# A change to a kernel

A Trainium2 kernel in raw Bass. Each change is traced through the code before it is run; then its result is given, and at the end why.

## The inputs

From the reference program:

~~~python
D_MODEL = 1024
BATCH = 1
SEQ = 256
DEPTH = 1
GRID_W = 64
CTX_LEN = 256
RMS_EPS = 1e-6
SHORT_CONV = 3
D_HYENA = 512
HYENA_ORDER = 2
HYENA_EMB_BANDS = 16
HYENA_EMB_DIM = 1 + 2 * HYENA_EMB_BANDS
HYENA_FILTER_HIDDEN = 64
HYENA_DECAY_TARGET = 1e-2
HYENA_MIN_DECAY = math.log(HYENA_DECAY_TARGET) / 1.5
HYENA_MAX_DECAY = math.log(HYENA_DECAY_TARGET) / 0.3
MLSTM_HEADS = 4
MLSTM_HEAD_DIM = 128
D_MLSTM = MLSTM_HEADS * MLSTM_HEAD_DIM
MLSTM_CHUNK = 128
N_BRANCHES = 2
HY_COLS = (HYENA_ORDER + 1) * D_HYENA
ML_COLS = 4 * D_MLSTM
GATE_COLS = 4 * MLSTM_HEADS
MERGE_COLS = N_BRANCHES * D_MODEL
ML_START = HY_COLS
GATE_START = ML_START + ML_COLS
MERGE_START = GATE_START + GATE_COLS
D_IN_PROJ = MERGE_START + MERGE_COLS
N_EXPERTS = 16
EC_CAPACITY_FACTOR = 2
D_FF_EXPERT = 2 * D_MODEL
DEPTH_2 = 2
N_HEADS = 8
N_KV_HEADS = 2
HEAD_DIM = 64
GQA_GROUP = N_HEADS // N_KV_HEADS
ATTN_WIDTH = N_HEADS * HEAD_DIM
KV_WIDTH = N_KV_HEADS * HEAD_DIM
WINDOW = 128
def setup_inputs(seed=0):
    out = dict(first_inputs(seed))
    for name, value in second_inputs(seed + 1).items():
        if name != "x":
            out[name + "_2"] = value
    return out
def setup_inputs(seed=0):
    import zlib
    import numpy as np
    out = dict(_drawn_inputs(seed))
    spreads = {}
    factors = {'b_ada': 2.824,
     'norm_mix_g': 7.892,
     'norm_ffn_g': 39.789,
     'hy_f_b1': 8.0,
     'hy_f_b2': 6.321,
     'ml_norm_g': 200.0,
     'b_gate_2': 8.0,
     'attn_sink_2': 27.794,
     'ctx': 8.0,
     'c_ctx': 8.0,
     'b_in': 4.137,
     'ml_conv': 8.0}
    for name, (base, spread) in spreads.items():
        noise = np.random.default_rng([zlib.crc32(name.encode()), seed]).standard_normal(out[name].shape)
        drawn = base * np.exp(spread * noise) if base else spread * noise
        out[name] = __import__('jax').numpy.asarray(drawn.astype(out[name].dtype))
    for name, factor in factors.items():
        out[name] = (out[name] * factor).astype(out[name].dtype)
    return out
~~~

## The kernel

This version passes the check below. Parts that the changes do not touch are left out, as marked.

~~~python
from contextlib import ExitStack
import numpy as np
import concourse.bass as bass
from concourse import mybir
from concourse.alu_op_type import AluOpType as ALU
F32 = mybir.dt.float32
F32R = mybir.dt.float32r
U32 = mybir.dt.uint32
ACT = mybir.ActivationFunctionType
X = mybir.AxisListType.X
P = 128
D = 1024
KD = D // P
T = 256
TT = T // P
# ... lines 16 to 22 left out
NE = 16
CAP = 2 * T // NE
DFE = 2 * D
FT = 22
LAYERS = 2
POOLS = (2, 4, 8, 16)
EPS = 1e-6
QSCALE = P ** -0.5
BIG = 30000.0
RING = 8
SLOT = 2048
FIRST_SLOTS = 54
EXPERT_SLOTS = 24
LAYER_SLOTS = 88
N_SLOTS = FIRST_SLOTS + NE * EXPERT_SLOTS + LAYERS * LAYER_SLOTS
# ... lines 38 to 44 left out
PAIRS = RING // 2
LAYERS_AT = FIRST_SLOTS + NE * EXPERT_SLOTS
FIRST_RING = 6
ADA_SLOTS = (tuple(range(8)), tuple(range(13, 29, 2)), (36, 37, 39, 40, 41, 43, 44, 45))
FIRST_SPLIT = (8, 9, 10, 11) + tuple(range(12, 28, 2)) + tuple(range(28, 36)) + (38, 42) + tuple(range(46, FIRST_SLOTS))
def first_place(n):
    return n if n < RING else (n - RING) % FIRST_RING
def first_turn(n):
    return 0 if n < RING else 1 + (n - RING) // FIRST_RING
LAST_BANKS = (6, 4, 5, 6, 4)
HEAD_UNITS = ((25, 26), (27,), (28, 29), (30,))
# ... lines 56 to 61 stand in the diff
FFN_SLOTS = [("up", 0), ("up", 1)]
for _i in range(1, FT // 2):
    FFN_SLOTS += [("up", 2 * _i), ("up", 2 * _i + 1), ("down", _i - 1)]
FFN_SLOTS.append(("down", FT // 2 - 1))
FFN_AT = (0, 54)
MIX_AT = 33
# ... lines 68 to 71 left out
PLACE = {n: i for i, n in enumerate(IN_TURN)}
COLS, N_COLS = offsets(("c", 16), ("g_mix", 8), ("g_ffn", 8), ("b_hy", 12), ("b_q", 4), ("b_k", 4), ("b_o", 4),
                       ("b_merge", 16), ("hy_conv", 36), ("ml_conv", 24), ("skip", 8), ("ml_g", 4),
                       ("f_b1", 1), ("f_b2", 1), ("b_gate", 4), ("eps", 1), ("one", 1),
# ... lines 76 to 80 left out
class Link:
    def __init__(self, eng, sem, trip=None, per_trip=0):
        self.eng, self.sem, self.trip, self.per_trip, self.n = eng, sem, trip, per_trip, 0
    def __call__(self, ins):
        self.n += 1
        ins.then_inc(self.sem, 1)
        self.eng.wait_ge(self.sem, self.n if self.trip is None else self.trip * self.per_trip + self.n)
    def close(self):
        assert self.trip is None or self.n == self.per_trip, self.n
# ... lines 90 to 104 left out
def build(nc, d):
    with ExitStack() as ctx:
        def sb(name, shape, dt=F32):
            return ctx.enter_context(nc.sbuf_tensor(name, shape, dt))
        signals = {}
        def sig(name):
            if name not in signals:
                signals[name] = ctx.enter_context(nc.semaphore(name))
            return signals[name]
        with nc.sbuf_tensor("ring_lo", [P, RING, SLOT], F32R) as ring_lo:
            pass
        ring = sb("ring", [P, RING, SLOT])
        cols = sb("cols", [P, N_COLS])
        lcols = sb("lcols", [P, N_LCOLS])
        const = sb("const", [P, 2 * P + T])
        ident, ones, iota = const[:, 0:P], const[:, P:2 * P], const[:, 2 * P:]
        with nc.sbuf_tensor("x_r", [P, SLOT], F32R) as x_r:
            pass
        x_tok = sb("x_tok", [P, TT, D])
        with nc.sbuf_tensor("area_nr", [P, 4096], F32R) as area_nr:
            pass
        area_n = sb("area_n", [P, 4096])
        with nc.sbuf_tensor("area_hr", [P, 4096], F32R) as area_hr:
            pass
        area_h = sb("area_h", [P, 4096])
        ada_rows = sb("ada_rows", [P, 3, 512])
        ada_cols = sb("ada_cols", [P, 2, 48])
        mod1 = sb("mod1", [P, 2, KD])
        mod2 = sb("mod2", [P, KD])
        stat = sb("stat", [P, 3, 4])
        silu_c = sb("silu_c", [P, KD, 32])
        vbias = sb("vbias", [P, HYC])
        wrouter = sb("wrouter", [P, KD, NE])
        topi = sb("topi", [P, NE * 2], U32)
        fin_rows = sb("fin_rows", [P, D])
        spare = sb("spare", [P, 2 * SLOT])
        sb("to_line", [P, 24])
        with ExitStack() as first:
            def early(name, n, dt=F32):
                return first.enter_context(nc.sbuf_tensor(name, [P, n], dt))
            tables = early("tables", N_TABS)
            spectra = early("spectra", ORDERS * 2 * TT * HYC)
            with nc.sbuf_tensor("hy_r", [P, 8 * T], F32R) as hy_r:
                pass
            hy_a = early("hy_a", 8 * T)
            k_area = early("k_area", H * 2 * T)
            q_area = early("q_area", H * T)
            tail = early("tail", EXTRA - N_TABS - 4 * TT * HYC - 8 * T - 3 * H * T)
        with nc.sbuf_tensor("ring_b", [P, RING, SLOT], F32) as ring_b:
            pass
        with nc.sbuf_tensor("w_hi", [P, SPLITS, SLOT], F32R) as w_hi:
            pass
        w_area = sb("w_area", [P, SPLITS * SLOT])
        u_both = sb("u_both", [P, KD, 2, T], F32R)
# ... lines 159 to 161 left out
        hid_hi = sb("hid_hi", [P, 4, T], F32R)
        hid_lo = sb("hid_lo", [P, 4, T], F32R)
        with nc.sbuf_tensor("att_r", [P, 4096], F32R) as att_r:
            pass
        att_area = sb("att_area", [P, 4096])
# ... lines 167 to 170 left out
        tabs2 = sb("tabs2", [P, N_TABS2])
        with nc.sbuf_tensor("expert_area", [P, 2560], F32) as expert_area:
            pass
        mixer_area = sb("mixer_area", [P, 2560])
        ps = ctx.enter_context(nc.psum_tensor("ps", [P, 8, 512], F32))
        def bank(i):
            return ps[:, i, :]
        def col(name, i=0, n=1, rows=P):
            return cols[0:rows, COLS[name] + i:COLS[name] + i + n]
        def lcol(name, i=0, n=1):
            return lcols[:, LCOLS[name] + i:LCOLS[name] + i + n]
        xn = area_n[:, 0:2048].rearrange("p (t d) -> p t d", t=TT)
# ... lines 183 to 185 left out
        xT = [area_hr[:, i * SLOT:(i + 1) * SLOT].rearrange("p (k t) -> p k t", k=KD) for i in range(2)]
        cT = [v[:, 0:SLOT].rearrange("p (k t) -> p k t", k=KD) for v in (hy_r, scan_r)]
        y_r = [v[:, 0:SLOT].rearrange("p (i t) -> p i t", i=8) for v in (area_hr, scan_r)]
# ... lines 189 to 246 left out
        scat = r.take(T)
# ... lines 248 to 255 left out
        igcols = r.take(2, NE)
        xe = r.take(KD, CAP)
        grow2 = area_n[:, 3072:4096]
        moe = ps[:, 0:4, :].rearrange("p (t b) n -> p t (b n)", t=TT)
        grow = expert_area[:, 1024:1024 + D]
        r = Region(expert_area, 0, 2560)
        sa = r.take(512)
        hid_e = r.take(512)
        hTe = r.take(4, P)
        ye = r.take(D)
        sq = expert_area[:, 0:D]
        norm_row = area_n[:, 2048:3072]
# ... lines 268 to 311 left out
        def _(sp):
# ... lines 313 to 316 left out
            sp.dma_start(hy_a[:, D:D + 2 * TT * P], d["tabs_half"]).then_inc(sig("half_loaded"), 16)
            sp.dma_start(x_tok[:, :, :], d["x"]).then_inc(sig("x_loaded"), 16)
# ... lines 319 to 324 left out
            def load(pair, n):
                half = (ring, ring_b)[pair // PAIRS]
                s = pair % PAIRS * 2
                sp.dma_start(half[:, s:s + 2, :].rearrange("p s n -> p (s n)"),
                             d["stream"][n]).then_inc(sig(f"pair_loaded{pair}"), 16)
            kept = [d["experts"][KEPT_EXPERT * EXPERT_SLOTS // 4 + i] for i in range(2)]
            for i in range(PAIRS):
                load(i, i)
            for i in range((FIRST_SLOTS - RING) // 2):
                if i == 3:
                    sp.dma_start(spare[:, :], kept[1][:, SLOT:3 * SLOT]).then_inc(sig("kept_loaded"), 16)
                sp.wait_ge(sig("slot_used"), 2 * i + (2 if i < 3 else 4))
                if 2 * i + 4 == FIRST_SPLIT[21] + 2:
                    sp.dma_start(x_tok[:, :, :], d["x"]).then_inc(sig("x_loaded"), 16)
                load(i % 3, PAIRS + i)
            sp.wait_ge(sig("z_done"), ORDERS)
            def load_four(q, n):
                half = (ring_b, ring)[q // 2]
                s = q % 2 * 4
                sp.dma_start(half[:, s:s + 4, :].rearrange("p s n -> p (s n)"),
                             d["experts"][n]).then_inc(sig(f"quad_loaded{q}"), 16)
            def load_two(q, part, loaded):
                s = (q - 2) * 4 + part * 2
                sp.dma_start(ring[:, s:s + 2, :].rearrange("p s n -> p (s n)"),
                             d["experts"][q][:, part * 2 * SLOT:(part + 1) * 2 * SLOT]).then_inc(loaded, 16)
            for q in range(2):
                load_four(q, q)
            sp.dma_start(lcols[:, 0:512], kept[0][:, SLOT + 5120:SLOT + 5632]).then_inc(sig("kept_loaded"), 16)
            sp.dma_start(vbias[:, :], kept[0][:, SLOT + 5632:]).then_inc(sig("kept_loaded"), 16)
            sp.wait_ge(sig("slot_used"), FIRST_SLOTS - 4)
            load_two(3, 0, sig("pair_loaded2"))
            sp.wait_ge(sig("slot_used"), FIRST_SLOTS - 2)
            load_two(2, 0, sig("pair_loaded0"))
            sp.wait_ge(sig("slot_used"), FIRST_SLOTS)
            load_two(2, 1, sig("quad_loaded2"))
            load_two(3, 1, sig("quad_loaded3"))
            sp.wait_ge(sig("x1_ready"), 3)
            sp.dma_start(tabs2[:, 0:2560], kept[0][:, SLOT:SLOT + 2560]).then_inc(sig("kept_loaded"), 16)
            sp.wait_ge(sig("grow_ps"), 2)
            sp.dma_start(ada_rows[:, :, :].rearrange("p r n -> p (r n)"),
                         kept[0][:, SLOT + 2560:SLOT + 4096]).then_inc(sig("kept_loaded"), 16)
            sp.wait_ge(sig("logits_ps"), 1)
            sp.dma_start(area_h[:, 768:1792], kept[0][:, SLOT + 4096:SLOT + 5120]).then_inc(sig("kept_loaded"), 16)
            sp.wait_ge(sig("top_ps"), 1)
            sp.dma_start(x_tok[:, :, :].rearrange("p t n -> p (t n)"), kept[1][:, 0:SLOT]).then_inc(sig("kept_loaded"), 16)
            kept_rev = KEPT_EXPERT * EXPERT_SLOTS // (2 * RING)
            def next_four(rev, q):
                sp.wait_ge(sig("slot_used"), rev * (2 * RING) + (FIRST_SLOTS - 2 * RING + 4 * q + 4))
                load_four(q, rev * QUADS + q)
            for s in range(4):
                sp.wait_ge(sig("slot_used"), FIRST_SLOTS + s + 1)
                sp.dma_start(ring_b[:, s, :], d["experts"][QUADS][:, s * SLOT:(s + 1) * SLOT]).then_inc(
                    sig("quad_loaded0") if s == 3 else sig("kept_loaded"), 16)
            for q in range(1, QUADS):
                next_four(1, q)
            with sp.Fori(2, kept_rev) as rev:
                for q in range(QUADS):
                    next_four(rev, q)
            sp.wait_ge(sig("slot_used"), kept_rev * (2 * RING) + (FIRST_SLOTS - 2 * RING + 4))
            sp.dma_start(ring_b[:, 0, :], kept[0][:, 0:SLOT]).then_inc(sig("quad_loaded0"), 16)
            sp.wait_ge(sig("slot_used"), kept_rev * (2 * RING) + (FIRST_SLOTS - 2 * RING + 8))
# ... lines 386 to 395 stand in the diff
            for t in range(TT):
                sp.wait_ge(sig("out_ready"), t + 1)
                sp.dma_start(d["out"][:, t, :], x_tok[:, t, :]).then_inc(sig("stored"), 16)
            sp.wait_ge(sig("stored"), TT * 16)
        @block.scalar
        def _(act):
            A = nc.scalar
            step = Link(act, sig("act_step"))
            def root_mean_square(step, src, scratch, at, ready, source=None, before=0):
                if source is not None:
                    A.activation(stat[:, 2, 0:1], col("eps"), ACT.Sqrt)
                for t in range(TT):
                    if source is not None:
                        act.wait_ge(source, before + t + 1)
                    step(A.activation(scratch, src[:, t, :], ACT.Square, accum_out=stat[:, at, t:t + 1]))
                    A.activation(stat[:, at, 2 + t:3 + t], stat[:, at, t:t + 1], ACT.Sqrt, scale=1.0 / D,
                                 bias=col("eps")).then_inc(ready, 1)
# ... lines 413 to 416 left out
            for n, h in enumerate((hid1, hid2)):
# ... lines 418 to 422 left out
            A.activation(w3_minus, w3_minus, ACT.Copy, scale=-1.0).then_inc(sig("hid_ready"), 1)
            act.wait_ge(sig("x_loaded"), 16)
            root_mean_square(step, x_tok, sq1, 0, sig("rms_ready"))
            act.wait_ge(sig("ctx_loaded"), 16)
            act.wait_ge(sig("rms_ready"), TT)
            root_mean_square(step, cn, sq1, 1, sig("rms_ready"))
# ... lines 429 to 435 left out
            def upper_first(i):
                n = FIRST_SPLIT[i]
                act.wait_ge(sig(f"pair_loaded{first_place(n) // 2}"), first_turn(n) * 16 + 16)
                if i == 0:
                    act.wait_ge(sig("norm_ready"), TT)
                elif i < 3:
                    act.wait_ge(sig("slot_used"), RING)
                else:
                    act.wait_ge(sig("slot_used"), FIRST_SPLIT[i - 3] + 1)
                A.copy(first_upper(i), ring[:, first_place(n), :]).then_inc(sig("first_hi"), 1)
# ... lines 446 to 448 left out
            for k in range(KD):
                act.wait_ge(sig("hT_ps"), k + 1)
                for i, out in enumerate((xT[0], cT[0])):
                    last = A.activation(out[:, k, :], bank(4 + (k + 1) % 4)[:, i * T:(i + 1) * T], ACT.Identity,
                                        scale=mod1[:, i, k:k + 1], bias=ada_cols[:, i, k:k + 1])
# ... lines 454 to 458 left out
            act.dma_start(fin_rows[:, :], d["fin_rows"][0]).then_inc(sig("fin_loaded"), 16)
# ... lines 460 to 462 left out
            def to_conv(c, bias, width):
# ... lines 464 to 466 left out
                A.activation(raw[:, c % 4, 0:width], b[:, 0:width], ACT.Identity,
                             bias=bias).then_inc(sig("unit_kept"), 1)
# ... lines 469 to 479 left out
            A.activation(lnb[0:H, :, :], lnb[0:H, :, :], ACT.Ln,
                         bias=col("one", rows=H)).then_inc(sig("softplus_ready"), 1)
# ... lines 482 to 485 left out
            A.activation(lnb[0:H, :, :], lnb[0:H, :, :], ACT.Exp, scale=-1.0).then_inc(sig("softplus_ready"), 1)
# ... lines 487 to 497 left out
            for h in range(H):
                b = unit_ready(21 + h)
                A.activation(oT[:, h, :], b[:, 0:T], ACT.Sigmoid, bias=col("b_o", h)).then_inc(sig("unit_kept"), 1)
# ... lines 501 to 505 left out
            def merge_gates(*units, of=ACT.Sigmoid):
                for n in units:
                    b, m = unit_ready(n), n - 25
                    A.activation(merge[:, m // 2, m % 2, :], b[:, 0:T], of,
                                 bias=col("b_merge", m)).then_inc(sig("unit_kept"), 1)
            for h in range(H):
                act.wait_ge(sig("gaps_ready"), h + 1)
                A.activation(ee, ee, ACT.Exp, scale=-1.0).then_inc(sig("decay_ready"), 1)
# ... lines 514 to 524 left out
            for o in range(ORDERS):
# ... lines 526 to 529 left out
                if o == 0:
                    merge_gates(31, of=ACT.Identity)
                    act.wait_ge(sig("hsum_ready"), 1)
                    A.activation(hstat, hstat, ACT.Sqrt, scale=1.0 / P, bias=col("eps")).then_inc(sig("hrms_ready"), 1)
# ... lines 534 to 538 left out
                else:
# ... lines 540 to 542 left out
                    act.wait_ge(sig("slot_used"), FIRST_SPLIT[21] + 1)
# ... lines 544 to 557 left out
            A.activation(stat[:, 2, 0:1], col("eps"), ACT.Sqrt)
            for t in range(TT):
                if t == 0:
                    act.wait_ge(sig("x1_ready"), 1)
                    step(A.activation(xn[:, t, :], x_tok[:, t, :], ACT.Square, accum_out=stat[:, 0, t:t + 1]))
                    offset = col("eps")
                else:
                    act.wait_ge(sig("x1_ready"), 2)
                    step(A.activation(xn[:, t, 0:512], x_tok[:, t, 0:512], ACT.Square, accum_out=stat[:, 2, 1:2]))
                    step(A.activation(stat[:, 2, 2:3], stat[:, 2, 1:2], ACT.Identity, scale=1.0 / D, bias=col("eps")))
                    act.wait_ge(sig("x1_ready"), 3)
                    step(A.activation(xn[:, t, 512:], x_tok[:, t, 512:], ACT.Square, accum_out=stat[:, 0, t:t + 1]))
                    offset = stat[:, 2, 2:3]
                A.activation(stat[:, 0, 2 + t:3 + t], stat[:, 0, t:t + 1], ACT.Sqrt, scale=1.0 / D,
                             bias=offset).then_inc(sig("rms_ready"), 1)
                if t == 1:
                    act.wait_ge(sig("grow_ps"), 2)
                    A.copy(grow2, ps[:, 2:4, :].rearrange("p b n -> p (b n)")).then_inc(sig("grow_ready"), 1)
                act.wait_ge(sig("h2T_ps"), t * 2 + 1)
                for k in range(4):
                    last = A.activation(h2T[:, k, t * P:(t + 1) * P], bank(4 + 2 * t)[:, k * P:(k + 1) * P],
                                        ACT.Identity, scale=mod2[:, k:k + 1], bias=ada_cols[:, 0, 24 + k:25 + k])
                last.then_inc(sig("h2T_ready"), 1)
            act.dma_start(norm_row, d["norm_rows"][0]).then_inc(sig("norm_row_loaded"), 16)
            act.wait_ge(sig("logits_ready"), 1)
            A.activation(aff, aff, ACT.Exp).then_inc(sig("exp_ready"), 1)
            with act.Fori(0, NE) as e:
                act.wait_ge(sig("a_ps"), e + 1)
# ... lines 586 to 592 stand in the diff
                elif n == ALONE[1]:
                    act.wait_ge(sig("slot_used"), base + ALONE[0] + 1)
                elif l == 0 and n in (0, 1, 2, 3):
                    act.wait_ge(sig("slot_used"), LAYERS_AT - RING)
                elif n == ALONE[0]:
                    act.wait_ge(sig("slot_used"), base - LAYER_SLOTS + ALONE[2] + 1)
                elif PLACE[n] >= SPLITS:
                    act.wait_ge(sig("slot_used"), base + IN_TURN[PLACE[n] - SPLITS] + 1)
                else:
                    act.wait_ge(sig("slot_used"), base - LAYER_SLOTS + IN_TURN[PLACE[n] - SPLITS] + 1)
                A.copy(upper_part(n), ring[:, n % RING, :]).then_inc(
                    sig("alone_hi_ready") if n in ALONE else sig("w_hi_ready"), 1)
            def upper_next(l, n):
                i = PLACE[n] + SPLITS
                if i < len(IN_TURN):
# ... lines 608 to 616 stand in the diff
                    at = l * 3 + n
                    if t == 0:
                        A.activation(stat[:, 2, 0:1], col("eps"), ACT.Sqrt)
                    act.wait_ge(sig("h_ready"), at * TT + t + 1)
                    step(A.activation(xn[:, t, :], x_tok[:, t, :], ACT.Square, accum_out=stat[:, 0, t:t + 1]))
                    A.activation(stat[:, 0, 2 + t:3 + t], stat[:, 0, t:t + 1], ACT.Sqrt, scale=1.0 / D,
                                 bias=col("eps")).then_inc(sig("rms2_ready"), 1)
                def upper_turned(n, t):
                    for b in range(2):
                        act.wait_ge(sig("uT_ps"), (l * 3 + n) * 4 + t * 2 + b + 1)
                        A.copy(u_hi[:, 4 * b:4 * b + 4, t * P:(t + 1) * P],
# ... lines 628 to 638 stand in the diff
                        upper_next(*before[0])
                        upper_turned(n, 0)
                        square(n, 1)
                        upper_turned(n, 1)
                    if n == 0:
                        act.dma_start(lcols[:, :], d["lcols"][l]).then_inc(sig("lcols_loaded"), 16)
                    if n == 0 or n == 2 and l + 1 < LAYERS:
                        act.dma_start(norm_row, d["norm_rows"][l * 3 + n + 1]).then_inc(sig("norm_row_loaded"), 16)
                    if before is None:
                        upper(0, 3)
                    else:
                        upper_next(*before[1])
                def ffn(f, before):
                    begin(2 * f, before)
                    at, base = FFN_AT[f], (l * 2 + f) * FT
                    for n, (kind, i) in enumerate(FFN_SLOTS[0:-2]):
# ... lines 655 to 669 left out
                        elif n >= 2:
                            upper_next(l, at + n)
                        if n == 28 and f == 0:
                            upper(l, ALONE[1])
                        elif n == 28 and l + 1 < LAYERS:
                            upper(l + 1, ALONE[0])
# ... lines 676 to 694 left out
                upper(l, MIX_AT + 7)
                def gate(k):
                    act.wait_ge(sig("gate_ps"), l * KD + k + 1)
                    for g in range(2):
                        last = A.activation(sgate[:, k, g, :], bank(6 + k % 2)[:, g * T:(g + 1) * T], ACT.Sigmoid,
                                            bias=lcol("b_gates", 8 * g + k))
# ... lines 701 to 709 left out
                def exponentials(t):
                    act.wait_ge(sig("max_ready"), l * TT + t + 1)
                    for h in range(8):
                        A.activation(att[:, t, h, :], att[:, t, h, :], ACT.Exp, bias=mst[:, t, 2, h:h + 1],
                                     accum_out=mst[:, t, 3, h:h + 1])
# ... lines 715 to 730 left out
                for g in range(4):
                    if g == 0:
                        act.wait_ge(sig("mixed_ps"), l + 1)
                    last = A.activation(mixT[:, 0, g, :], bank(2 + g // 2)[:, (g % 2) * T:(g % 2 + 1) * T], ACT.Copy,
                                        scale=lcol("pool_scale", g))
# ... lines 736 to 744 left out
                act.dma_start(norm_row, d["norm_rows"][l * 3 + 2]).then_inc(sig("norm_row_loaded"), 16)
# ... lines 746 to 751 left out
            act.dma_start(fin_rows[:, :], d["fin_rows"][1]).then_inc(sig("fin_loaded"), 16)
            root_mean_square(step, x_tok, xn[:, 0, :], 0, sig("rms_ready"), sig("h_ready"), LAYERS * 3 * TT)
        @block.vector
        def _(dve):
# ... lines 756 to 1031 left out
            def two_banks(b):
                return ps[:, b:b + 2, :].rearrange("p b n -> p (b n)")
            dve.wait_ge(sig("ada_cols_ready"), 3)
            step(V.scalar_tensor_tensor(mod2[:, :], ada_cols[:, 0, 32:40], 1.0, col("g_ffn", 0, 8),
# ... lines 1036 to 1040 left out
            def first_sum(t):
                dve.wait_ge(sig("mixed1_ps"), t + 1)
                step(V.tensor_tensor(gtmp[:, t, :], two_banks(4 + 2 * t), grow, ALU.mult))
                V.tensor_tensor(x_tok[:, t, :], x_tok[:, t, :], gtmp[:, t, :], ALU.add).then_inc(sig("x1_ready"), 1)
            def second_norm(t):
                dve.wait_ge(sig("rms_ready"), 2 * TT + t + 1)
                step(V.reciprocal(stat[:, 0, t:t + 1], stat[:, 0, 2 + t:3 + t]))
                V.tensor_scalar(xn[:, t, :], x_tok[:, t, :], stat[:, 0, t:t + 1], None,
# ... lines 1049 to 1059 left out
            for c in range(2):
                a = slice(c * 512, (c + 1) * 512)
                dve.wait_ge(sig("mixed1_ps"), 2 + c)
                step(V.tensor_tensor(gtmp[:, 1, a], bank(6 + c), grow[:, a], ALU.mult))
                V.tensor_tensor(x_tok[:, 1, a], x_tok[:, 1, a], gtmp[:, 1, a], ALU.add).then_inc(sig("x1_ready"), 1)
# ... lines 1065 to 1067 left out
            lg = ps[:, 4:8:2, 0:NE]
            step(V.tensor_reduce(esum, lg, X, ALU.max))
            V.tensor_tensor(aff, lg, esum.unsqueeze(2).broadcast_to([P, TT, NE]),
# ... lines 1071 to 1073 left out
            step(V.reciprocal(esum, esum))
            V.tensor_tensor(aff, aff, esum.unsqueeze(2).broadcast_to([P, TT, NE]),
                            ALU.mult).then_inc(sig("route_ready"), 1)
            dve.wait_ge(sig("affT_ps"), 1)
            for n in range(CAP // 8):
                v, i = topv[0:NE, 8 * n:8 * n + 8], topi[0:NE, 8 * n:8 * n + 8]
                src = bank(5)[0:NE, 0:T] if n == 0 else affT[0:NE, :]
                step(V.max(v, src))
                step(V.max_index(i, v, src))
                if n < CAP // 8 - 1:
                    step(V.match_replace(affT[0:NE, :], v, src, -1.0))
            step(V.tensor_copy(topf[0:NE, :], topi[0:NE, :]))
            V.tensor_tensor(bdiag[0:NE], ident[0:NE, 0:NE].unsqueeze(2).broadcast_to([NE, NE, CAP]),
                            topf[0:NE, :].unsqueeze(1).broadcast_to([NE, NE, CAP]),
                            ALU.mult).then_inc(sig("route_ready"), 1)
            V.tensor_copy(rep[0:NE, 0], topf[0:NE, :].unsqueeze(1).broadcast_to([NE, 4, CAP]))
            V.tensor_copy(rep[0:NE, 1], topv[0:NE, :].unsqueeze(1).broadcast_to([NE, 4, CAP])).then_inc(sig("route_ready"), 1)
            dve.wait_ge(sig("top_ps"), 1)
            for a in (slice(0, CAP), slice(CAP, NE * CAP)):
                for t in range(TT):
                    last = V.tensor_scalar(sel[:, t, a], bank(6)[:, a], col("token", t), None, ALU.is_equal)
                last.then_inc(sig("route_ready"), 1)
# ... lines 1096 to 1102 stand in the diff
                                ALU.mult).then_inc(sig("xe_scaled"), 1)
# ... lines 1104 to 1118 stand in the diff
                else:
                    dve.wait_ge(sig("w_hi_ready"), l * len(IN_TURN) + PLACE[n] + 1)
                V.tensor_tensor(ring_lo[:, n % RING, :], ring[:, n % RING, :], upper_part(n).bitcast(F32),
                                ALU.subtract).then_inc(sig("alone_ready") if n in ALONE else sig("w_ready"), 1)
            def lower_next(l, n):
                i = PLACE[n] + SPLITS
                if i < len(IN_TURN):
# ... lines 1126 to 1133 stand in the diff
                    step(V.reciprocal(stat[:, 0, t:t + 1], stat[:, 0, 2 + t:3 + t]))
# ... lines 1135 to 1141 stand in the diff
                    dve.wait_ge(sig("rms2_ready"), at * TT + t + 1)
                    step(V.reciprocal(stat[:, 0, t:t + 1], stat[:, 0, 2 + t:3 + t]))
                    dve.wait_ge(sig("norm_row_loaded"), at * 16 + 16)
                    V.scalar_tensor_tensor(xn[:, t, :], x_tok[:, t, :], stat[:, 0, t:t + 1], norm_row,
                                           ALU.mult, ALU.mult).then_inc(sig("norm2_ready"), 1)
                def lower_turned(n, t, b):
                    dve.wait_ge(sig("u_hi_ready"), (l * 3 + n) * 4 + t * 2 + b + 1)
                    u = slice(4 * b, 4 * b + 4), slice(t * P, (t + 1) * P)
                    V.tensor_tensor(u_lo[:, u[0], u[1]], bank(2 * t + b).rearrange("p (k q) -> p k q", k=4),
                                    u_hi[:, u[0], u[1]].bitcast(F32), ALU.subtract).then_inc(sig("u_ready"), 1)
                def add_ffn(done, t):
                    dve.wait_ge(sig("down_step"), done * DOWN_STEPS - 1 + t)
                    V.scalar_tensor_tensor(x_tok[:, t, :], two_banks(2 * t), 0.5, x_tok[:, t, :],
                                           ALU.mult, ALU.add).then_inc(sig("h_ready"), 1)
                def add_mixer(done, t):
                    dve.wait_ge(sig("mixer_ps"), (done - 1) * TT + t + 1)
                    V.tensor_tensor(x_tok[:, t, :], two_banks(2 * t), x_tok[:, t, :],
# ... lines 1159 to 1168 stand in the diff
                        lower_turned(n, 0, 0)
                        add(done, 1)
                        lower_turned(n, 0, 1)
# ... lines 1172 to 1177 stand in the diff
                        lower(0, 2)
                    else:
                        lower_next(*before[0])
                    at, base = FFN_AT[f], (l * 2 + f) * FT
                    for n, (kind, i) in enumerate(FFN_SLOTS[0:-2]):
                        if kind == "up":
# ... lines 1184 to 1212 left out
                        if n == 0:
                            if before is None:
                                lower(0, 3)
                            else:
                                lower_next(*before[1])
                        elif n == 1:
# ... lines 1219 to 1221 left out
                        if n == 28 and f == 0:
                            lower(l, ALONE[1])
                        elif n == 28 and l + 1 < LAYERS:
                            lower(l + 1, ALONE[0])
# ... lines 1226 to 1326 left out
        def _(pe):
            M = nc.tensor
            pending = [0]
            def mm(out, lhsT, rhs, start=True, stop=True, ready=None, free=0, **more):
# ... lines 1331 to 1334 left out
                elif pending[0]:
                    ins.then_inc(sig("slot_used"), pending[0])
                    pending[0] = 0
            def turn(out, src, rows=P, ready=None):
# ... lines 1339 to 1341 left out
                elif pending[0]:
                    ins.then_inc(sig("slot_used"), pending[0])
                    pending[0] = 0
            def slot(n):
                pe.wait_ge(sig(f"pair_loaded{first_place(n) // 2}"), first_turn(n) * 16 + 16)
# ... lines 1347 to 1354 left out
            def expert_slot(two, n):
                at = (n + RING) % (2 * RING)
                turn = two * (2 * EXPERT_SLOTS // (2 * RING)) + n // (2 * RING)
                pe.wait_ge(sig(f"quad_loaded{n % (2 * RING) // 4}"), turn * 16 + 16)
# ... lines 1359 to 1649 left out
            def stream_in(t):
                pe.wait_ge(sig("x1_ready"), 1 + 2 * t)
                for c in range(2):
                    mm(bank(2 * t + c), ident, x_tok[:, t, c * 512:(c + 1) * 512], start=True, stop=False)
# ... lines 1654 to 1656 left out
            for t in range(TT):
                for k in range(KD):
                    if k % 4 == 0:
                        pe.wait_ge(sig("h2T_ready") if k == 0 else sig("h2T_ready_v"), t + 1)
                    mm(bank(4 + 2 * t)[:, 0:NE], h2T[:, k, t * P:(t + 1) * P], wrouter[:, k, :],
                       start=k == 0, stop=k == KD - 1, ready=sig("logits_ps") if t == 1 and k == KD - 1 else None)
            pe.wait_ge(sig("route_ready"), 1)
            for t in range(TT):
                turn(bank(5)[0:NE, t * P:(t + 1) * P], aff[:, t, :], ready=sig("affT_ps") if t == 1 else None)
# ... lines 1666 to 1668 left out
            mm(bank(6), ones[0:NE, :], bdiag[0:NE].rearrange("p e c -> p (e c)"), ready=sig("top_ps"))
            pe.wait_ge(sig("route_ready"), 3)
            for a in range(2):
                turn(bank(7)[:, a * NE:(a + 1) * NE], rep[0:NE, a].rearrange("p g c -> p (g c)"), rows=NE,
                     ready=sig("top_ps") if a == 1 else None)
            pe.wait_ge(sig("route_ready"), 4)
            def expert(two, half, closing=False, kept=False):
                e = two * 2 + half
                if kept:
                    pe.wait_ge(sig("kept_loaded"), 10 * 16)
                at = half * EXPERT_SLOTS
                for k in range(KD):
                    for t in range(TT):
                        mm(bank(5)[:, k * CAP:(k + 1) * CAP], xn[:, t, k * P:(k + 1) * P],
                           sel[:, t, bass.ds(e * CAP, CAP)], start=t == 0, stop=t == 1,
                           ready=sig("xg_ps") if k == KD - 1 and t == 1 else None)
                pe.wait_ge(sig("xe_ready"), e + 1)
                pe.wait_ge(sig("route_ready"), 5)
                for i, ready in enumerate((sig("a_ps"), sig("b_ps"))):
                    for k in range(KD):
                        if kept and i == 0 and k in KEPT:
                            w = [kept_block((k - 1) * 4 + g) for g in range(4)]
                        else:
                            if half == 0 and i == 1 and k in (0, 4):
                                pe.wait_ge(sig(f"pair_loaded{k // 2}"), EARLY_TURNS[k // 2] * 16 + 16)
                            v = expert_slot(two, at + i * KD + k)
# ... lines 1695 to 1698 left out
                               ready=ready if k == KD - 1 and g == 3 else None)
                pe.wait_ge(sig("hid_e_ready"), e + 1)
                for q in range(4):
                    turn(bank(4)[:, q * P:(q + 1) * P], hid_e[:, q * P:(q + 1) * P],
                         ready=sig("hTe_ps") if q == 3 else None)
                pe.wait_ge(sig("hTe_ready"), e + 1)
# ... lines 1705 to 1710 stand in the diff
                            k = 2 * i + j
                            q, g = k % 4, k // 4
                            last = c == j == 1
                            mm(bank(6 + c)[32 * q:32 * q + 32, :], hTe[:, q, 32 * g:32 * g + 32],
# ... lines 1715 to 1723 stand in the diff
            with pe.Fori(0, NE // 2 - 1) as two:
                for half in range(2):
                    expert(two, half)
            expert(NE // 2 - 1, 0, kept=True)
            expert(NE // 2 - 1, 1, True)
            for l in range(LAYERS):
                def turn_half(at, t):
                    pe.wait_ge(sig("norm2_ready"), at * TT + t + 1)
                    for k in range(KD):
                        turn(bank(2 * t + k // 4)[:, k % 4 * P:(k % 4 + 1) * P], xn[:, t, k * P:(k + 1) * P],
# ... lines 1734 to 1738 left out
                def split(n):
# ... lines 1740 to 1743 left out
                    return upper_part(n), ring_lo[:, n % RING, :]
# ... lines 1745 to 1764 left out
                def two_halves(w, x, k0, k1, ready, after):
                    for t in range(TT):
                        for i in range(2):
                            v = w[i](t)
                            for j in range(2):
                                k = k0 + 2 * i + j
                                for c in range(2):
                                    a = j * 1024 + c * 512
                                    last = j == c == 1
                                    if t == i == 1 and last and after is not None:
# ... lines 1775 to 1995 left out
def lay_out(a):
# ... lines 1997 to 2012 left out
    ML = 3 * HYC
# ... lines 2014 to 2021 left out
    stream = [ada[0], paired(tiles(w_in[:, ML + 512:ML + 1024])), rows_in(w_in[:, ML + 1024:ML + 1536], 4)]
# ... lines 2023 to 2050 left out
    experts = slots[FIRST_SLOTS:LAYERS_AT]
# ... lines 2052 to 2081 left out
    out["fin_rows"] = np.stack([np.tile(a["final_norm_g"][None, :], (P, 1)), np.tile(a["final_norm_2"][None, :], (P, 1))])
# ... lines 2083 to 2095 left out
~~~

## The check

Each version is built for the chip and then run in the instruction-level simulator with its race detector on. The run must end, and the outputs must be finite and agree with the reference within bounds. A version can fail by a data race, a semaphore race, a deadlock, NaN or inf, wrong values, a read of memory that it has not written, or a refusal by the build. The simulator fills memory that was never written with NaN and refuses most reads of bytes that still belong to an earlier tile.

## Change 1, to the kernel above

~~~diff
--- before.py
+++ after.py
@@ -56,6 +56,7 @@
 EARLY_TURNS = [sum(first_place(_n) // 2 == _p for _n in range(0, FIRST_SLOTS, 2)) for _p in range(PAIRS)]
 LAYER_TURNS = [_n + (_p in (0, 2)) for _p, _n in enumerate(EARLY_TURNS)]
 QUADS = 4
+LAST_REV = NE * EXPERT_SLOTS // (2 * RING) - 1
 KEPT_EXPERT = NE - 2
 KEPT = range(1, 7)
 EXTRA = RING * SLOT
@@ -386,10 +387,23 @@
             sp.dma_start(ring_b[:, 7, :], kept[1][:, 3 * SLOT:]).then_inc(sig("quad_loaded1"), 16)
             for q in range(2, QUADS):
                 next_four(kept_rev, q)
-            with sp.Fori(kept_rev + 1, NE * EXPERT_SLOTS // (2 * RING)) as rev:
+            for rev in range(kept_rev + 1, LAST_REV):
                 for q in range(QUADS):
                     next_four(rev, q)
-            with sp.Fori(0, LAYERS * LAYER_SLOTS // RING) as rev:
+            for q in range(QUADS - 1):
+                next_four(LAST_REV, q)
+            sp.wait_ge(sig("slot_used"), LAST_REV * (2 * RING) + FIRST_SLOTS)
+            last = d["experts"][LAST_REV * QUADS + 3]
+            sp.dma_start(ring[:, 4:6, :].rearrange("p s n -> p (s n)"), last[:, 0:2 * SLOT]).then_inc(sig("quad_loaded3"), 16)
+            sp.dma_start(ring[:, 6, :], last[:, 2 * SLOT:3 * SLOT]).then_inc(sig("kept_loaded"), 16)
+            sp.dma_start(ring[:, 7, :], last[:, 3 * SLOT:]).then_inc(sig("last_loaded"), 16)
+            sp.wait_ge(sig("slot_used"), LAYERS_AT - RING + 2)
+            sp.dma_start(ring[:, 0, :], d["stream"][FIRST_SLOTS // 2][:, 0:SLOT]).then_inc(sig("quad_loaded0"), 16)
+            sp.dma_start(ring[:, 1, :], d["stream"][FIRST_SLOTS // 2][:, SLOT:]).then_inc(sig("pair_loaded0"), 16)
+            for i in range(1, PAIRS):
+                sp.wait_ge(sig("slot_used"), LAYERS_AT - RING + 2 * i + 2)
+                load(i, FIRST_SLOTS // 2 + i)
+            with sp.Fori(1, LAYERS * LAYER_SLOTS // RING) as rev:
                 for i in range(PAIRS):
                     sp.wait_ge(sig("slot_used"), rev * RING + (LAYERS_AT - RING + 2 * i + 2))
                     load(i, rev * PAIRS + (FIRST_SLOTS // 2 + i))
@@ -586,7 +600,10 @@
                 A.activation(sa, bank(4), ACT.Silu).then_inc(sig("sa_ready"), 1)
             def upper(l, n):
                 turn = l * (LAYER_SLOTS // RING) + (LAYER_TURNS[n % RING // 2] + n // RING)
-                act.wait_ge(sig(f"pair_loaded{n % RING // 2}"), turn * 16 + 16)
+                if l == n == 0:
+                    act.wait_ge(sig("quad_loaded0"), LAST_REV * 16 + 32)
+                else:
+                    act.wait_ge(sig(f"pair_loaded{n % RING // 2}"), turn * 16 + 16)
                 base = l * LAYER_SLOTS + LAYERS_AT
                 if n == ALONE[2]:
                     act.wait_ge(sig("slot_used"), base + MIX_AT + 17)
@@ -608,9 +625,22 @@
                     upper(l, IN_TURN[i])
                 elif l + 1 < LAYERS:
                     upper(l + 1, IN_TURN[i - len(IN_TURN)])
-            for n in range(2):
-                upper(0, n)
-            root_mean_square(step, moe, sq, 0, sig("rms_ready"), sig("moe_ps"))
+            def meet(t):
+                act.wait_ge(sig("moe_ps"), t + 1)
+                A.activation(sq, moe[:, t, :], ACT.Square, accum_out=stat[:, 0, t:t + 1])
+                act.wait_ge(sig("h_ready"), t + 1)
+                step(A.activation(xn[:, t, :], x_tok[:, t, :], ACT.Square, accum_out=stat[:, 1, 2 + t:3 + t]))
+                step(A.activation(stat[:, 2, 1 + t:2 + t], stat[:, 0, t:t + 1], ACT.Identity, scale=EPS / D,
+                                  bias=stat[:, 1, 0:1]))
+                A.activation(stat[:, 1, 2 + t:3 + t], stat[:, 1, 2 + t:3 + t], ACT.Sqrt, scale=1.0 / D,
+                             bias=stat[:, 2, 1 + t:2 + t]).then_inc(sig("rms2_ready"), 1)
+                A.activation(stat[:, 0, 2 + t:3 + t], stat[:, 0, t:t + 1], ACT.Sqrt, scale=1.0 / D,
+                             bias=col("eps")).then_inc(sig("rms_ready"), 1)
+            A.activation(stat[:, 2, 0:1], col("eps"), ACT.Sqrt)
+            step(A.activation(stat[:, 1, 0:1], col("eps"), ACT.Square))
+            upper(0, 0)
+            meet(0)
+            upper(0, 1)
             act.dma_start(tabs2[:, :], d["tabs2"]).then_inc(sig("tabs2_loaded"), 16)
             for l in range(LAYERS):
                 def square(n, t):
@@ -628,11 +658,9 @@
                                bank(2 * t + b).rearrange("p (k q) -> p k q", k=4)).then_inc(sig("u_hi_ready"), 1)
                 def begin(n, before):
                     if before is None:
-                        square(n, 0)
-                        square(n, 1)
-                        if l == n == 0:
-                            upper(0, 2)
                         upper_turned(n, 0)
+                        meet(1)
+                        upper(0, 2)
                         upper_turned(n, 1)
                     else:
                         square(n, 0)
@@ -1096,7 +1124,7 @@
             dve.wait_ge(sig("top_ps"), 2)
             step(V.tensor_copy(igcols, bank(7)[:, 0:2 * NE].rearrange("p (a e) -> p a e", a=2)))
             dve.wait_ge(sig("grow_ready"), 2)
-            with dve.Fori(0, NE) as e:
+            def expert(e, closing=False):
                 dve.wait_ge(sig("xg_ps"), e + 1)
                 V.tensor_tensor(xe, bank(5)[:, 0:KD * CAP].rearrange("p (k c) -> p k c", k=KD),
                                 mod2[:, :].unsqueeze(2).broadcast_to([P, KD, CAP]),
@@ -1104,15 +1132,24 @@
                 dve.wait_ge(sig("xe_scaled"), e + 1)
                 V.tensor_tensor(xe, xe, ada_cols[:, 0, 24:32].unsqueeze(2).broadcast_to([P, KD, CAP]),
                                 ALU.add).then_inc(sig("xe_ready"), 1)
-                V.tensor_scalar(scat, iota, igcols[:, 0, bass.ds(e, 1)], igcols[:, 1, bass.ds(e, 1)],
-                                ALU.is_equal, ALU.mult).then_inc(sig("scat_ready"), 1)
+                i = slice(e, e + 1) if closing else bass.ds(e, 1)
+                V.tensor_scalar(scat, iota, igcols[:, 0, i], igcols[:, 1, i],
+                                ALU.is_equal, ALU.mult)
                 dve.wait_ge(sig("b_ps"), e + 1)
                 dve.wait_ge(sig("sa_ready"), e + 1)
                 V.tensor_tensor(hid_e, sa, bank(5), ALU.mult).then_inc(sig("hid_e_ready"), 1)
                 dve.wait_ge(sig("hTe_ps"), e + 1)
                 V.tensor_copy(hTe, bank(4).rearrange("p (q c) -> p q c", q=4)).then_inc(sig("hTe_ready"), 1)
                 dve.wait_ge(sig("ye_ps"), e + 1)
-                V.tensor_tensor(ye, two_banks(6), grow2, ALU.mult).then_inc(sig("ye_ready"), 1)
+                if closing:
+                    for c in range(2):
+                        a = slice(c * 512, (c + 1) * 512)
+                        V.tensor_tensor(ye[:, a], bank(6 + c), grow2[:, a], ALU.mult).then_inc(sig("ye_ready"), 1)
+                else:
+                    V.tensor_tensor(ye, two_banks(6), grow2, ALU.mult).then_inc(sig("ye_ready"), 1)
+            with dve.Fori(0, NE - 1) as e:
+                expert(e)
+            expert(NE - 1, True)
             def lower(l, n):
                 if n in ALONE:
                     dve.wait_ge(sig("alone_hi_ready"), l * len(ALONE) + ALONE.index(n) + 1)
@@ -1126,8 +1163,19 @@
                     lower(l, IN_TURN[i])
                 elif l + 1 < LAYERS:
                     lower(l + 1, IN_TURN[i - len(IN_TURN)])
-            for n in range(2):
-                lower(0, n)
+            def gained(t):
+                dve.wait_ge(sig("moe_ps"), t + 1)
+                V.tensor_tensor(x_tok[:, t, :], moe[:, t, :], fin_rows[:, :], ALU.mult).then_inc(sig("h_ready"), 1)
+            def first_u(t):
+                dve.wait_ge(sig("rms2_ready"), t + 1)
+                step(V.reciprocal(stat[:, 1, 2 + t:3 + t], stat[:, 1, 2 + t:3 + t]))
+                dve.wait_ge(sig("norm_row_loaded"), 16)
+                V.scalar_tensor_tensor(xn[:, t, :], x_tok[:, t, :], stat[:, 1, 2 + t:3 + t], norm_row,
+                                       ALU.mult, ALU.mult).then_inc(sig("norm2_ready"), 1)
+            def first_h(t):
+                dve.wait_ge(sig("rms_ready"), 3 * TT + t + 1)
+                step(V.reciprocal(stat[:, 0, t:t + 1], stat[:, 0, 2 + t:3 + t]))
+                step(V.tensor_scalar(x_tok[:, t, :], x_tok[:, t, :], stat[:, 0, t:t + 1], None, ALU.mult))
             def final_norm(before, done, src):
                 for t in range(TT):
                     dve.wait_ge(sig("rms_ready"), before + t + 1)
@@ -1135,7 +1183,8 @@
                     V.scalar_tensor_tensor(x_tok[:, t, :], src[:, t, :], stat[:, 0, t:t + 1], fin_rows[:, :],
                                            ALU.mult, ALU.mult).then_inc(done, 1)
             dve.wait_ge(sig("fin_loaded"), 16)
-            final_norm(3 * TT, sig("h_ready"), moe)
+            gained(0)
+            lower(0, 0)
             for l in range(LAYERS):
                 def norm(n, t):
                     at = l * 3 + n
@@ -1159,10 +1208,12 @@
                                     ALU.add).then_inc(sig("h_ready"), 1)
                 def begin(n, add, done):
                     if add is None:
-                        norm(n, 0)
-                        norm(n, 1)
+                        first_u(0)
+                        gained(1)
                         lower_turned(n, 0, 0)
                         lower_turned(n, 0, 1)
+                        lower(0, 1)
+                        first_u(1)
                     else:
                         add(done, 0)
                         norm(n, 0)
@@ -1172,6 +1223,9 @@
                         norm(n, 1)
                     lower_turned(n, 1, 0)
                     lower_turned(n, 1, 1)
+                    if add is None:
+                        first_h(0)
+                        first_h(1)
                 def ffn(f, add, done, before):
                     begin(2 * f, add, done)
                     if before is None:
@@ -1705,6 +1759,10 @@
                 if half == 0:
                     pe.wait_ge(sig("kept_loaded"), 10 * 16)
                 for i in range(8):
+                    if closing and i == 6:
+                        pe.wait_ge(sig("kept_loaded"), 11 * 16)
+                    elif closing and i == 7:
+                        pe.wait_ge(sig("last_loaded"), 16)
                     w = expert_slot(two, at + 2 * KD + i)
                     for c in range(2):
                         for j in range(2):
@@ -1715,9 +1773,10 @@
                                w[:, j * 1024 + c * 512:j * 1024 + (c + 1) * 512], start=g == 0, stop=g == 3,
                                free=int(last), ready=sig("ye_ps") if last and i == 7 else None)
                 pe.wait_ge(sig("ye_ready"), e + 1)
-                pe.wait_ge(sig("scat_ready"), e + 1)
                 for t in range(TT):
                     for c in range(2):
+                        if closing and t == 0 and c == 1:
+                            pe.wait_ge(sig("ye_ready"), e + 2)
                         mm(bank(2 * t + c), scat[:, t * P:(t + 1) * P], ye[:, c * 512:(c + 1) * 512],
                            start=False, stop=closing, ready=sig("moe_ps") if closing and c == 1 else None)
                 assert pending[0] == 0
~~~

### Trace

1. Hunks in order.
 - `LAST_REV` = 16*24//16 - 1 = 23.
 - SP: rev 22 unrolled; rev 23 quad 3 split over `quad_loaded3`, `kept_loaded`, `last_loaded`; first layer pair split over `quad_loaded0` (ring slot 0) and `pair_loaded0` (slot 1); remaining Fori starts at 1.
 - ACT: `upper(0, 0)` waits on `quad_loaded0`; `meet(t)` replaces the moe mean square and the first `square`; it touches stat, sq, xn, `rms_ready`, `rms2_ready`. `begin` is reordered.
 - DVE: the expert body becomes a function, `scat_ready` goes, and the closing expert writes `ye` in two halves. `gained`, `first_u`, `first_h` replace the first `final_norm` and the first `norm`.
 - PE: closing waits on `kept_loaded`, `last_loaded` and `ye_ready` e+2; the `scat_ready` wait goes.

2. Revolutions. `kept_rev` = 14*24//16 = 21. The range(22, 23) gives rev 22. Then q = 0..2 run with rev 23. Quad 3 waits 23*16 + 54 = 422, equal to `next_four`'s 368 + 38 + 12 + 4 = 422. `experts[95]` holds expert slots 380..383. Slot 380 has n % 16 = 12, so it sits at (12+8) % 16 = 4 in `ring`, the destination of the new DMAs. The bytes agree.

3. Do PE's waits cover the split? Expert 15 owns 360..383, and its eight down slots are 376..383. i = 4, 5 are 380, 381 under `quad_loaded3`, whose wait at 24*16 matches its 24th increment. i = 6 is 382 under `kept_loaded` 176, and i = 7 is 383 under `last_loaded` 16. Counting `kept_loaded`: spare, lcols, vbias, tabs2, ada_rows, area_h, x_tok, then s = 0..2, ten in all. The new one is the eleventh. Could it meet a wait for 160? Those sit at `half == 0` or `kept`, last in expert 14. The new DMA needs slot_used 422, reached inside expert 15, so no.

4. Layer start. `LAYERS_AT` = 438. Slots 376 and 377 occupy ring 0 and 1, and their use brings slot_used to 54 + 378 = 432, the awaited value. `quad_loaded0` has revs 0..23, 24 increments = 384, and the new one makes 400. `upper(0, 0)` waits 23*16 + 32 = 400. PE's last waits on it, for 384, belong to slots 368 to 371, before 432 can be reached. `pair_loaded0` still gets one increment for this turn, so `upper(0, 1)` keeps its count. The rest load at 434, 436, 438 and then rev 1..21, as before. `lower(0, 0)` reads ring slot 0 after `w_hi_ready` 1, which carries ACT's wait with it.

5. `upper_part(0)` aliases `ring_b`. Its branch still waits slot_used 430, after slot 375, the last slot in `ring_b`. Unchanged.

6. `scat` without its semaphore. DVE writes scat, then hid_e, hTe and ye in order, and PE waits `ye_ready`. VectorE is a strict FIFO, and the later increment follows the earlier write's completion, with several waits between. Rewriting scat for e+1 comes after `xg_ps` e+2, which PE issues after the scatter matmuls of e. Closed both ways.

7. Closing `ye`. Fifteen loop trips give 15, then two increments give 17. With e = 15, PE waits 16, issues t=0,c=0 on `ye[:, 0:512]`, then waits 17 before c=1. For t=1 both are complete. For e = 14 PE waits 15. `slice(15, 16)` selects the same column as `bass.ds`.

8. Arithmetic of `meet`. Let S = sum moe², g = moe*fin, G = sum g². `stat[:, 2, 1+t]` = S*EPS/D + eps². The root is sqrt(G/D + eps*S/D + eps²). The old u is g*r / sqrt(r²G/D + eps) with 1/r² = S/D + eps, which equals g over exactly that root. `first_u` multiplies by its reciprocal and norm_row. `first_h` then leaves x_tok = g*r, the old h. Values hold up to rounding.

9. Hazards inside `meet` on ACT. The Square over moe has no step, but the next Square has one, and its completion on a FIFO engine follows. `stat[:, 2, 1+t]` is stepped before use as bias, and so is `stat[:, 1, 0:1]`. Indices reach `stat[:, 2, 2]` and `stat[:, 1, 3]`, inside [3, 4]. `sq` covers sa and hid_e, both last read before `moe_ps` 1. xn was last read by expert 15's gather, also earlier.

10. Counts. `rms_ready` stands at 6 and `meet` makes 7 and 8, the values `first_h` awaits. `rms2_ready`, `norm2_ready` and `h_ready` each reach 1, 2 as before.

11. Deadlock by hand. DVE: gained(0), lower(0,0), first_u(0), gained(1), lower_turned(0,0), (0,1), lower(0,1), first_u(1). ACT: upper(0,0), meet(0), upper(0,1), upper_turned t=0, meet(1), upper(0,2), upper_turned t=1. meet(0) needs gained(0); first_u(0) needs meet(0); PE turns t=0; lower(0,1) needs upper(0,1), already issued; meet(1) needs gained(1), issued before any wait on `u_hi_ready`; first_u(1) needs meet(1). No cycle appears.

12. PSUM reuse. PE turns into banks 0, 1 only after `norm2_ready` 1, which follows gained(0) on DVE and meet(0)'s read through `rms2_ready`. Banks 2, 3 follow likewise from first_u(1). x_tok: ACT's Square finishes before `rms2_ready`, and `first_h` writes later. The add of FFN 0 follows `first_h`, which is stepped. The norm_row reload follows upper_turned(0, 1), hence first_u(1). The tabs2 DMA comes after `moe_ps` 1, while the kept data there belonged to expert 14.

13. One overlap stays. `act.wait_ge(sig("moe_ps"), t + 1)` followed by a Square of `moe[:, t, :]`, and `dve.wait_ge(sig("moe_ps"), t + 1)` followed by `gained`, read the same two banks with nothing between. For t=0 both may wake together. The Trainium skill, on the PSUM page, counts a ScalarE read against a VectorE read of one bank and quadrant as a collision on silicon. As memory accesses two reads are no data race, and values do not depend on their order. The skill does not say whether the simulator models read against read. The old code kept them apart through `rms_ready`.

14. Operands: `gained` takes one PSUM input and one SBUF; the bias and scalar operands are [P, 1] SBUF columns; the halves of `ye` read one bank each. All legal, and no SBUF tensor is added.

15. Weighing. Counts, aliases and algebra close. The riskiest new access is DVE's read of `moe[:, 0, :]` beside ACT's; only the fact that both are reads closes it for a race detector. Its reuse by PE is closed by the wait on `norm2_ready`. The forecast is a pass, with a bank conflict as the main alternative.

Verdict before the run: it passes the check (chance of passing: 72 in 100).

### Result

The version failed with a data race.

~~~text
PsumBankConflict: PSUM bank conflict (core 0): Activation READ(ps) and the earlier DVE READ(ps) both use PSUM bank 0, partitions 0-31, and nothing orders them: the earlier instruction is DVE instruction #509 and engine Activation is only synchronized with DVE instructions through #508.
Prior Instruction I-2444 : DVE TensorTensor wait:S[moe_ps]>=1 out=[dt.float32@x_tok_set:[[2048, 128], [1, 1024]]] in=[dt.float32@ps_set:[[4096, 128], [1, 1024]], dt.float32@fin_rows_set:[[1024, 128], [1, 1024]]] op=AluOpType.mult  update:S[h_ready]++1
Current Instruction I-672 : ACT Activation wait:S[moe_ps]>=1 out=[dt.float32@expert_area_set:[[2560, 128], [1, 1024]], dt.float32@stat_set:[[12, 128], [1, 1]]] in=[dt.float32@ps_set:[[4096, 128], [1, 1024]], 0, 1, 0] func=ActivationFunctionType.Square 
~~~

## Trying a fix

Step 13 found it: for `t` = 0, ACT's Square in `meet` and `gained`, DVE #509, share bank 0 after `moe_ps` >= 1, while ACT is ordered only through DVE #508. Putting the `h_ready` wait before that Square orders both halves.

~~~diff
--- before.py
+++ after.py
@@ -628,6 +628,6 @@
             def meet(t):
                 act.wait_ge(sig("moe_ps"), t + 1)
+                act.wait_ge(sig("h_ready"), t + 1)
                 A.activation(sq, moe[:, t, :], ACT.Square, accum_out=stat[:, 0, t:t + 1])
-                act.wait_ge(sig("h_ready"), t + 1)
                 step(A.activation(xn[:, t, :], x_tok[:, t, :], ACT.Square, accum_out=stat[:, 1, 2 + t:3 + t]))
                 step(A.activation(stat[:, 2, 1 + t:2 + t], stat[:, 0, t:t + 1], ACT.Identity, scale=EPS / D,
~~~

`gained(t)` raises `h_ready` on completion, so ACT's read of the two banks now follows DVE's, for both values of `t`. No count changes. `gained(0)` needs nothing from `meet`, and `gained(1)` needs only `rms2_ready` 1 from `meet(0)`, so no cycle forms. PE still reuses the banks after `norm2_ready`, behind both reads. The remaining risk is a second fault in the split loads or left-out lines that the first stop hid. Chance of passing: 83 in 100.

The patched version passed the check.

The pass, not run on a chip, confirms that the pair in `meet` and `gained` was the fault and that the split loads hid no second one that the check sees. The patch cures it: DVE's multiply completes before ACT opens either bank. It gives up the overlap of those two reads for each `t`, and makes ACT's `moe_ps` wait redundant. The rest of the change stays.

## Why change 1 failed

The deciding rule is on the PSUM page of the Trainium skill: two different engines may not use one bank and quadrant at once, reads against reads included. Before the change `final_norm` waited on `rms_ready`, raised after ACT's Square. On a chip the page measured `PSUM_COLLISION` and mostly wrong read data when such reads overlap. Overlap is possible here, since nothing orders the two reads.

The trace in hindsight. Step 13 found the exact pair and quoted both waits, then dismissed it: "As memory accesses two reads are no data race". The result shows that the check reports a PSUM bank conflict as a data race. Step 15 repeated the error by letting "only the fact that both are reads" close the access; that closes a race on bytes, not a bank conflict. Step 13 also left open whether the simulator models the case; the message shows that it does.

Step 12 checked PE's reuse of the banks, not the two readers against each other.

To carry over. When a change leaves accesses of two different engines among TensorE, ScalarE and VectorE unordered, compare their PSUM operands by bank and quadrant, reads against reads included. Where they share one, require waits that order the two accesses, directly or through another engine.
